# Two-layer transformer backbone with dense feed-forward and routed experts

A Trainium2 kernel in raw Bass, and a series of changes to it. Each change is traced through the code, then its result is given.

The kernel runs a two-layer backbone on five hand-synchronised engine streams. SP streams weight pieces into `raw`, ACT rounds them to float32r high parts in `whi`, DVE subtracts to get the low parts in `wlo`, and PE multiplies both parts and posts `s_mm`. Layer 0 ends in a dense feed-forward: a loop of five 512-column slices and a 256-column remainder, whose down products land in `bank[6]` and `bank[7]` and are added by DVE into `A`. Layer 1 routes 256 tokens to eight experts; each expert gathers up to 128 tokens through `bank[2]` and `bank[3]`, runs seven slices, and scatters back through the same two banks into `yacc`. A second pass over the experts runs only if some expert holds more than 128 tokens, and counted semaphores order the engines against each other.

## The inputs

The reference program's inputs, by name, type and shape:

~~~text
x: float32 [1, 256, 1024]
c: float32 [1, 1024]
ctx: float32 [1, 256, 1024]
c_ctx: float32 [1024]
w_mod: float32 [2, 1024, 6144]
b_mod: float32 [2, 6144]
norm_g: float32 [2, 4, 1024]
w_in: float32 [2, 1024, 3328]
sinks: float32 [2, 8]
w_att_o: float32 [2, 512, 1024]
pool_w: float32 [2, 4, 128, 128]
pool_scale: float32 [2, 512]
w_pool_o: float32 [2, 512, 1024]
w_out: float32 [2, 1024, 1024]
w_ffn_gate: float32 [1, 1024, 2816]
w_ffn_up: float32 [1, 1024, 2816]
w_ffn_down: float32 [1, 2816, 1024]
w_router: float32 [1, 1024, 8]
b_router: float32 [1, 8]
w_exp_gate: float32 [1, 8, 1024, 3584]
w_exp_up: float32 [1, 8, 1024, 3584]
w_exp_down: float32 [1, 8, 3584, 1024]
~~~

## The kernel

This version passes the check below. Parts that the changes do not touch are left out, as marked.

~~~python
from contextlib import ExitStack
import numpy as np
import concourse.bass as bass
from concourse import mybir
F32 = mybir.dt.float32
F32R = mybir.dt.float32r
I32 = mybir.dt.int32
ALU = mybir.AluOpType
ACT = mybir.ActivationFunctionType
AX_X = mybir.AxisListType.X
P = 128
D = 1024
KT = D // P
L = 256
LB = L // P
DEPTH = 2
HD, NH, NKV = 64, 8, 2
QC = NH // NKV
ATT = NH * HD
GRID_W, ROPE_BASE, WINDOW = 64, 10000.0, 128
POOL_WINDOWS = (2, 4, 8, 16)
NG = len(POOL_WINDOWS)
N_MOD = 6
MCH = N_MOD * D // 512
MT = N_MOD * KT
D_FF, D_EXP, NE = 2816, 3584, 8
EPS, NEG = 1e-6, -1e30
FFULL = D_FF // 512
FREM = D_FF - FFULL * 512
XS = D_EXP // 512
XU = 6 * XS
KVC, PC, GC = ATT, ATT + 2 * NKV * HD, ATT + 2 * NKV * HD + 512
(LG, T1, T2, RK, RK2, F1, F2, SEL, M8, DIF, EXD, DNR, W1, W2, CW, POS, POSM, CNT, FLAG, CURG, CURS, CURW) = np.cumsum(
    [0, 16, 128, 128, 16, 16, 16, 16, 16, 16, 2, 2, 2, 2, 2, 16, 16, 16, 8, 2, 2, 2]).tolist()
V_G, V_PS, V_BM = 2 * KT, 2 * KT + DEPTH * 4 * KT, 2 * KT + DEPTH * 4 * KT + DEPTH * NG
V_ALL = V_BM + DEPTH * MT
K_ID, K_TRI, K_IO, K_JLT, K_COS, K_SIN, K_MASK = 0, 128, 256, 384, 448, 576, 704
K_ALL = K_MASK + LB * 2 * L
def constants():
# ... lines 40 to 47 left out
    for b in range(LB):
        pos = t[b * P:(b + 1) * P]
        for axis, at in enumerate((pos // GRID_W, pos % GRID_W)):
# ... lines 51 to 53 left out
            k[:, c0:c0 + 2 * half] = np.tile(np.cos(ang), 2)
# ... lines 55 to 63 left out
def weight_plan(w):
    plan = []
    def piece(name, src, rows, width, groups):
        plan.append((name, src.rearrange("(j p) n -> p j n", p=P), rows, width, groups))
    def pair(name, m, c, groups):
        for k0 in (0, 4):
            piece(name, m[k0 * P:(k0 + 4) * P, c:c + 512], 4, 512, groups)
    for l in range(DEPTH):
        nb = 2 * LB if l + 1 < DEPTH else LB
        wi = w["w_in"][l]
        def mod(m):
            pair(f"m{m}.{l}", w["w_mod"][l], m * 512, 1)
# ... lines 76 to 96 left out
        if l == 0:
            for f in range(FFULL):
                c = f * 512
                pair(f"fg{f}", w["w_ffn_gate"][0], c, nb)
                pair(f"fu{f}", w["w_ffn_up"][0], c, nb)
                for n in range(2):
                    piece(f"fd{f}.{n}", w["w_ffn_down"][0][c:c + 512, n * 512:(n + 1) * 512], 4, 512, nb)
            c = FFULL * 512
            piece("fgr", w["w_ffn_gate"][0][:, c:], 8, FREM, nb)
            piece("fur", w["w_ffn_up"][0][:, c:], 8, FREM, nb)
            piece("fdr", w["w_ffn_down"][0][c:, :], 2, D, 2 * nb)
    return plan
def backbone(nc, x, c, ctx, c_ctx, w_mod, b_mod, norm_g, w_in, sinks, w_att_o, pool_w, pool_scale,
# ... lines 110 to 113 left out
    NU = len(plan)
# ... lines 115 to 120 left out
    GM = before[NU]
    FN = first["fg0"]
    es = ExitStack()
    with es:
        def sb(name, shape, dt=F32):
            return es.enter_context(nc.sbuf_tensor(name, shape, dt))
# ... lines 127 to 129 left out
        X = sb("X", [P, 2 * LB, D])
        K = sb("K", [P, K_ALL])
        ones = sb("ones", [P, P])
        VT = sb("VT", [P, V_ALL])
# ... lines 134 to 138 left out
        SC = [sb(f"SC{i}", [P, KT, 2]) for i in range(2)]
        GG = [sb(f"GG{i}", [P, KT, 2]) for i in range(2)]
# ... lines 141 to 156 left out
        def at(name, kb, shape, dt=F32):
            return nc.alloc_sbuf_tensor_at(name, shape, dt, offset=base + int(kb * 1024))
        hTh = at("hTh", 0, [P, KT, 512], F32R)
        hTl = at("hTl", 16, [P, KT, 512], F32R)
        A = at("A", 32, [P, 2 * LB, D])
# ... lines 162 to 173 left out
        V = at("V", r1 + 42, [P, 2 * LB, P])
# ... lines 175 to 177 left out
        PT = at("PT", r1 + 49, [P, 2, 4, P])
# ... lines 179 to 189 left out
        xn = A[:, 0:LB, :]
        yacc = A[:, LB:2 * LB, :]
        xgm = at("xgm", 0, [P, KT, P])
        xgh = at("xgh", r1, [P, KT, P], F32R)
# ... lines 194 to 202 left out
        bank = [es.enter_context(nc.psum_tensor(f"bank{i}", [P, 512], F32)) for i in range(8)]
        def sem(name):
            return es.enter_context(nc.semaphore(name))
# ... lines 206 to 253 left out
        s_ah = sem("att_high")
        s_al = sem("att_low")
        s_ao = sem("att_gated")
        s_pl = sem("pooled")
        s_plc = sem("pooled_copied")
        s_mx = sem("pool_mixed")
        s_mxh = sem("pool_high")
        s_mxl = sem("pool_low")
        s_g1 = sem("gate1_sigmoid")
        s_po = sem("pool_gated")
        s_mg = sem("merged")
        s_mgt = sem("merged_transposed")
        s_mgh = sem("merged_high")
        s_mgl = sem("merged_low")
        s_y = sem("y_copied")
        s_dg = sem("diag_ready")
        s_gb = sem("gain_rows")
        s_ys = sem("y_scaled")
        s_xu = sem("x_updated")
        s_z = sem("zeroed")
        s_si = sem("silu_ready")
        s_hid = sem("hidden_ready")
        s_ht = sem("hidden_transposed")
        s_h2h = sem("hidden_high")
        s_h2l = sem("hidden_low")
        s_da = sem("down_added")
        s_wr = sem("router_high")
        s_wrl = sem("router_low")
        s_lg = sem("logits_psum")
        s_rt = sem("router_steps")
        s_rx = sem("router_exp")
        s_cnt = sem("counts_psum")
        s_flag = sem("flag_ready")
        s_gat = sem("gather_matrix")
        s_gsc = sem("scatter_weights")
        s_gst = sem("scatter_transposed")
        s_gsc2 = sem("scatter_copied")
        s_cur = sem("expert_columns")
        s_xg = sem("gathered")
        s_xgm = sem("gathered_modulated")
        s_xgh = sem("gathered_high")
        s_xgl = sem("gathered_low")
        s_ysl = sem("yslot_copied")
        s_sc = sem("scattered")
        s_sca = sem("scatter_added")
        s_moe = sem("experts_done")
        s_out = sem("out_stored")
# ... lines 301 to 305 left out
        R_SEL = 17
        R_DIF = 4
        H0 = 4 * (FFULL + 1)
        def blocks(l):
            return 2 * LB if l + 1 < DEPTH else LB
        def units_of(l):
            return [(s, h, b) for s in range(blocks(l) // LB) for h in range(NH) for b in range(LB)]
# ... lines 313 to 319 left out
        def _(sp):
# ... lines 321 to 323 left out
            while n < NU:
                if n == FN:
                    with sp.Fori(0, FFULL) as f:
                        for j in range(6):
                            m = w_ffn_gate[0] if j < 2 else w_ffn_up[0] if j < 4 else w_ffn_down[0]
# ... lines 329 to 333 left out
                            sp.dma_start(raw[(FN + j) % 3][:, :].rearrange("p (j n) -> p j n", j=4),
                                         src.rearrange("(j p) n -> p j n", p=P)).then_inc(s_raw[(FN + j) % 3], 16)
                    n += 6 * FFULL
                    continue
                _, src, rows, width, _ = plan[n]
# ... lines 339 to 350 left out
                def up(kind, f):
                    m = (w_exp_gate if kind < 2 else w_exp_up)[0].rearrange("e d f -> (e d) f")
                    return m[bass.ds(e * D + (kind % 2) * 512, 512), bass.ds(f * 512, 512)]
                def down(h, f):
                    m = w_exp_down[0].rearrange("e f d -> (e f) d")
                    return m[bass.ds(e * D_EXP + f * 512, 512), h * 512:h * 512 + 512]
# ... lines 357 to 398 left out
        def _(act):
# ... lines 400 to 405 left out
            def ahead(n):
                if n + 2 < NU:
                    split(n + 2)
# ... lines 409 to 416 left out
            def squares(i, src):
                nb = norm_nb[i]
                for t in range(nb):
                    if i + t:
                        act.wait_ge(s_sq, norm_at[i] + t)
                    act.activation(junk[:, :], src(t), ACT.Square, accum_out=ssq[:, t:t + 1]).then_inc(s_sq, 1)
                act.wait_ge(s_sq, norm_at[i] + nb)
                if i:
                    act.wait_ge(s_rs, i)
                act.activation(sdev[:, 0:nb], ssq[:, 0:nb], ACT.Sqrt, bias=epst[:, 0:1], scale=1.0 / D).then_inc(s_sd, 1)
            def build(i, bi, streams):
                if i == 0:
                    act.wait_ge(s_x, 32)
                else:
                    act.wait_ge(s_xu, xu_at[i])
                squares(i, lambda t: X[:, t, :])
                for k in range(KT):
                    act.wait_ge(s_hm, hm_at[bi] + streams * (k + 1))
                    w = streams * L
                    act.activation(hTh[:, k, 0:w], hmod[:, k % 2, 0:w], ACT.Copy).then_inc(s_hh, 1)
# ... lines 437 to 444 left out
            for l in range(DEPTH):
# ... lines 446 to 537 left out
                if l == 0:
                    with act.Fori(0, FFULL) as f:
                        def split_f(j):
                            s = (FN + j) % 3
                            act.wait_ge(s_raw[s], 16 * ((FN + j) // 3 + 1) + f * 32)
                            act.wait_ge(s_mm, before[FN] + 4 * (j - 2) + f * 24)
                            act.activation(whi[s][:, :], raw[s][:, :], ACT.Copy).then_inc(s_hi, 1)
                        for j in range(6):
# ... lines 546 to 555 left out
                                split_f(j + 2)
                            else:
                                split_f(j + 2)
                            if j == 4:
                                for t in range(2, 4):
                                    act.wait_ge(s_ht, t + 1 + f * 4)
                                    act.activation(h2h[:, t, :, :].rearrange("p j t -> p (j t)"), bank[2 + t][:, :],
                                                   ACT.Copy).then_inc(s_h2h, 1)
                    n = FN + 6 * FFULL
                    ahead(n)
                    for t in range(4):
                        act.wait_ge(s_mm, before[n] + t + 1)
                        act.activation(sg[:, t, 0:FREM], bank[t][:, 0:FREM], ACT.Silu).then_inc(s_si, 1)
                    ahead(n + 1)
                    for t in range(4):
                        act.wait_ge(s_ht, 4 * FFULL + t + 1)
                        act.activation(h2h[:, t, 0:FREM // P, :].rearrange("p j t -> p (j t)"),
                                       bank[4 + t % 2][:, 0:FREM], ACT.Copy).then_inc(s_h2h, 1)
                    ahead(n + 2)
                    act.wait_ge(s_da, 8 * (FFULL + 1))
                    squares(3, lambda t: A[:, t, :])
            act.wait_ge(s_route_in, 16)
            act.activation(wrh[:, :, :], wr[:, :, :], ACT.Copy).then_inc(s_wr, 1)
            act.wait_ge(s_rt, R_DIF)
            act.activation(route[:, EXD:EXD + LB], route[:, DIF:DIF + LB], ACT.Exp).then_inc(s_rx, 1)
            def split_x(E, j, f):
                act.wait_ge(s_raw[j], 16 * ((NU // 3 if j < 3 else 0) + 1) + E * (16 * XS) + f * 16)
                act.wait_ge(s_mm, GM - 2 + j + E * XU + f * 6)
                act.activation(whi[j % 3][:, :], rawm[j][:, :], ACT.Copy).then_inc(s_hi, 1)
            def hidden_x(E, f):
                act.wait_ge(s_ht, H0 + 1 + E * XS + f)
                act.activation(h2hm[:, :, :].rearrange("p j t -> p (j t)"), bank[4][:, :], ACT.Copy).then_inc(s_h2h, 1)
            def gathered(E):
                act.wait_ge(s_xgm, KT * (E + 1))
                act.activation(xgh[:, :, :].rearrange("p k t -> p (k t)"),
                               xgm[:, :, :].rearrange("p k t -> p (k t)"), ACT.Copy).then_inc(s_xgh, 1)
            def expert(b, e, last):
                E = e + b * NE
                split_x(E, 2, 0)
                split_x(E, 3, 0)
                act.wait_ge(s_mm, GM + 2 + E * XU)
                act.activation(sgm[:, :], bank[0][:, :], ACT.Silu).then_inc(s_si, 1)
                split_x(E, 4, 0)
                split_x(E, 5, 0)
                act.wait_ge(s_gst, E + 1)
                act.activation(Sct[:, :], bank[5][:, 0:LB * P], ACT.Copy).then_inc(s_gsc2, 1)
                hidden_x(E, 0)
                def slice_(f):
                    split_x(E, 0, f)
                    split_x(E, 1, f)
                    act.wait_ge(s_mm, GM + E * XU + f * 6)
                    act.activation(sgm[:, :], bank[0][:, :], ACT.Silu).then_inc(s_si, 1)
                    for j in range(2, 6):
                        split_x(E, j, f)
                    hidden_x(E, f)
                with act.Fori(1, XS) as f:
                    slice_(f)
                if not last:
                    gathered(E + 1)
                    split_x(E, 0, XS)
                    split_x(E, 1, XS)
                for h in range(2):
                    if h == 0:
                        act.wait_ge(s_mm, GM + XU + E * XU)
                    act.activation(yslot[:, h * 512:(h + 1) * 512], bank[6 + h][:, :], ACT.Copy).then_inc(s_ysl, 1)
            def expert_pass(b):
                gathered(b * NE)
                with act.Fori(0, NE - 1) as e:
                    expert(b, e, False)
                expert(b, NE - 1, True)
# ... lines 626 to 633 left out
            act.wait_ge(s_moe, 1)
            squares(7, lambda t: yacc[:, t, :])
        @block.vector
        def _(dve):
# ... lines 638 to 642 left out
            def ahead(n):
                if n + 2 < NU:
                    split(n + 2)
# ... lines 646 to 661 left out
            def rms(i):
                dve.wait_ge(s_sd, i + 1)
                dve.reciprocal(rstd[:, 0:norm_nb[i]], sdev[:, 0:norm_nb[i]]).then_inc(s_rs, 1)
                dve.wait_ge(s_rs, i + 1)
            def build(i, bi, streams, which):
                rms(i)
                for t in range(norm_nb[i]):
                    dve.tensor_scalar(A[:, t, :], X[:, t, :], rstd[:, t:t + 1], None, ALU.mult).then_inc(s_xn, 1)
                dve.wait_ge(s_col, col_of[bi])
                for k in range(KT + 1):
                    if k < KT:
                        dve.wait_ge(s_tr, KT * bi + k + 1)
                        if k >= 2:
                            dve.wait_ge(s_h, KT * bi + k - 1)
                        for s in range(streams):
                            dve.tensor_scalar(hmod[:, k % 2, s * L:(s + 1) * L], bank[4 + k % 2][:, s * L:(s + 1) * L],
                                              SC[which][:, k, s:s + 1], modT[:, 24 * which + k, s:s + 1],
                                              ALU.mult, ALU.add).then_inc(s_hm, 1)
                    if k:
                        dve.wait_ge(s_hh, KT * bi + k)
                        w = streams * L
                        dve.tensor_tensor(hTl[:, k - 1, 0:w], hmod[:, (k - 1) % 2, 0:w],
                                          hTh[:, k - 1, 0:w].bitcast(F32), ALU.subtract).then_inc(s_h, 1)
# ... lines 685 to 738 left out
            for l in range(DEPTH):
# ... lines 740 to 772 left out
                def scale_scores(a):
# ... lines 774 to 785 left out
                    dve.wait_ge(s_sm, u + 1)
                    dve.tensor_reduce(negmax0[:, u % 2:u % 2 + 1], Pb[:, u % 2, 0:kw], AX_X, ALU.max,
                                      negate=True).then_inc(s_nm0, 1)
                    dve.wait_ge(s_nm0, u + 1)
# ... lines 790 to 863 left out
                    dve.wait_ge(s_mgh, KT * l + k + 1)
                    dve.tensor_tensor(hTl[:, k, 0:nb * P], bank[4 + k % 2][:, 0:nb * P],
                                      hTh[:, k, 0:nb * P].bitcast(F32), ALU.subtract).then_inc(s_mgl, 1)
                dve.wait_ge(s_col, 4 * l + 4)
                gain_diag(0, streams)
                for h in range(2):
                    n = first[f"o{h}.{l}"]
                    ahead(n)
                    ahead(n + 1)
                    for t in range(nb):
                        dve.wait_ge(s_mm, before[n + 1] + t + 1)
                        dve.tensor_copy(A[:, t, h * 512:(h + 1) * 512], bank[t][:, :]).then_inc(s_y, 1)
                add_normed(4 * l + 1, lambda t: A[:, t, :])
                dve.wait_ge(s_gb, gb_at[4 * l + 1] + streams)
                gain_diag(1, streams)
                dve.wait_ge(s_xu, xu_at[4 * l + 2])
                build(4 * l + 2, 2 * l + 1, streams, 1)
                if l == 0:
                    dve.wait_ge(s_tr, 2 * KT)
                    dve.memset(A[:, :, :], 0.0).then_inc(s_z, 1)
                    dve.wait_ge(s_z, 1)
                    def add_down(q, f, h, t, src, c):
                        dve.wait_ge(s_mm, before[FN] + 16 + q + 1 + f * 24)
                        dve.tensor_tensor(A[:, t, c:c + 512], A[:, t, c:c + 512], src, ALU.add).then_inc(s_da, 1)
                    with dve.Fori(0, FFULL) as f:
                        def split_f(j):
                            s = (FN + j) % 3
                            dve.wait_ge(s_hi, FN + j + 1 + f * 6)
                            dve.tensor_tensor(wlo[s][:, :], raw[s][:, :], whi[s][:, :].bitcast(F32),
                                              ALU.subtract).then_inc(s_lo, 1)
                        def gate_f(t):
                            dve.wait_ge(s_mm, before[FN] + 12 + t + 1 + f * 24)
                            dve.wait_ge(s_si, t + 1 + f * 4)
                            dve.tensor_tensor(sg[:, t, :], bank[t][:, :], sg[:, t, :], ALU.mult).then_inc(s_hid, 1)
                        def low_f(t):
                            dve.wait_ge(s_h2h, t + 1 + f * 4)
                            dve.tensor_tensor(h2l[:, t, :, :].rearrange("p j t -> p (j t)"), bank[4 + t % 2][:, :],
                                              h2h[:, t, :, :].bitcast(F32).rearrange("p j t -> p (j t)"),
                                              ALU.subtract).then_inc(s_h2l, 1)
                        for j in range(4):
                            split_f(j + 2)
                        gate_f(0)
                        gate_f(1)
                        low_f(0)
                        gate_f(2)
                        low_f(1)
                        gate_f(3)
                        split_f(6)
                        low_f(2)
                        for q in range(8):
                            if q == 4:
                                split_f(7)
                            dve.wait_ge(s_da, q + f * 8)
                            add_down(q, f, q // 4, q % 4, bank[6 + q % 2][:, :], (q // 4) * 512)
                            if q == 0:
                                low_f(3)
                    n = FN + 6 * FFULL
                    ahead(n)
                    ahead(n + 1)
                    for t in range(4):
                        dve.wait_ge(s_mm, before[n + 1] + t + 1)
                        dve.wait_ge(s_si, 4 * FFULL + t + 1)
                        dve.tensor_tensor(sg[:, t, 0:FREM], bank[t][:, 0:FREM], sg[:, t, 0:FREM],
                                          ALU.mult).then_inc(s_hid, 1)
                        dve.wait_ge(s_h2h, 4 * FFULL + t + 1)
                        dve.tensor_tensor(h2l[:, t, 0:FREM // P, :].rearrange("p j t -> p (j t)"),
                                          bank[4 + t % 2][:, 0:FREM],
                                          h2h[:, t, 0:FREM // P, :].bitcast(F32).rearrange("p j t -> p (j t)"),
                                          ALU.subtract).then_inc(s_h2l, 1)
                    ahead(n + 2)
                    for q in range(8):
                        dve.wait_ge(s_mm, before[n + 2] + q + 1)
                        dve.wait_ge(s_da, 8 * FFULL + q)
                        dve.tensor_tensor(A[:, q // 2, (q % 2) * 512:(q % 2 + 1) * 512],
                                          A[:, q // 2, (q % 2) * 512:(q % 2 + 1) * 512], bank[6 + q % 2][:, :],
                                          ALU.add).then_inc(s_da, 1)
                    add_normed(3, lambda t: A[:, t, :])
            step = [0]
            def R(c, w=LB * NE):
                return route[:, c:c + w]
            def R3(c):
                return route[:, c:c + LB * NE].rearrange("p (b e) -> p b e", b=LB)
            def did(ins):
                step[0] += 1
                ins.then_inc(s_rt, 1)
                dve.wait_ge(s_rt, step[0])
            dve.wait_ge(s_wr, 1)
            dve.tensor_tensor(wrl[:, :, :], wr[:, :, :], wrh[:, :, :].bitcast(F32), ALU.subtract).then_inc(s_wrl, 1)
            dve.wait_ge(s_lg, 1)
            did(dve.tensor_tensor(R3(LG), bank[0][:, 0:LB * NE].rearrange("p (b e) -> p b e", b=LB),
                                  brB[:, None, :].to_broadcast([P, LB, NE]), ALU.add))
            for b in range(LB):
                did(dve.max(route[:, M8 + 8 * b:M8 + 8 * b + 8], route[:, LG + NE * b:LG + NE * (b + 1)]))
            did(dve.tensor_tensor(R(DIF, LB), route[:, M8 + 1:M8 + 10:8], route[:, M8:M8 + 9:8], ALU.subtract))
            assert step[0] == R_DIF
# ... lines 959 to 967 left out
                did(dve.tensor_tensor(t1, t1, t2, ALU.add))
                did(dve.tensor_reduce(route[:, RK + NE * b:RK + NE * (b + 1)], t1, AX_X, ALU.add))
            did(dve.tensor_scalar(R(F1), R(RK), 0.0, None, ALU.is_equal))
            did(dve.tensor_scalar(R(F2), R(RK), 1.0, None, ALU.is_equal))
            did(dve.tensor_tensor(R(SEL), R(F1), R(F2), ALU.add))
            assert step[0] == R_SEL
            dve.wait_ge(s_rx, 1)
            did(dve.tensor_scalar(R(DNR, LB), R(EXD, LB), 1.0, None, ALU.add))
            did(dve.reciprocal(R(W1, LB), R(DNR, LB)))
            did(dve.tensor_tensor(R(W2, LB), R(EXD, LB), R(W1, LB), ALU.mult))
            for f, w in ((F1, W1), (F2, W2)):
                did(dve.tensor_tensor(R3(f), R3(f), route[:, w:w + LB, None].to_broadcast([P, LB, NE]), ALU.mult))
            did(dve.tensor_tensor(R(CW), R(F1), R(F2), ALU.add))
            dve.wait_ge(s_cnt, 1)
            did(dve.scalar_tensor_tensor(R(POS), bank[1][:, 0:LB * NE], 1.0, R(SEL), ALU.add, ALU.mult))
            did(dve.tensor_scalar(R(POSM), R(POS), -1.0, None, ALU.add))
            did(dve.tensor_reduce(R(CNT, 1), bank[1][:, LB * NE:LB * NE + NE], AX_X, ALU.max))
            dve.tensor_scalar(R(FLAG, 1).bitcast(I32), R(CNT, 1), float(P), None, ALU.is_gt).then_inc(s_flag, 1)
            dve.wait_ge(s_flag, 1)
            dve.memset(yacc[:, :, :], 0.0).then_inc(s_z, 1)
            dve.wait_ge(s_z, 2)
            def split_x(E, j, f):
                dve.wait_ge(s_hi, NU + j + 1 + E * XU + f * 6)
                dve.tensor_tensor(wlo[j % 3][:, :], rawm[j][:, :], whi[j % 3][:, :].bitcast(F32),
                                  ALU.subtract).then_inc(s_lo, 1)
            def columns_of(src, e, out):
                v = src.rearrange("p (b e) -> p b e", b=LB)
                return dve.tensor_copy(out, v[:, :, e:e + 1] if isinstance(e, int) else v[:, :, bass.ds(e, 1)])
            def gather_matrix(b, e, E):
                columns_of(R(POSM), e, route[:, CURG:CURG + LB, None]).then_inc(s_cur, 1)
                dve.wait_ge(s_cur, E * 3 + 1)
                for t in range(LB):
                    dve.tensor_scalar(Gat[:, t, :], K[:, K_IO:K_IO + P], float(b * P), route[:, CURG + t:CURG + t + 1],
                                      ALU.add, ALU.is_equal).then_inc(s_gat, 1)
            def gathered(E):
                for k in range(KT):
                    dve.wait_ge(s_xg, 2 * E + k // 4 + 1)
                    dve.tensor_scalar(xgm[:, k, :], bank[2 + k // 4][:, (k % 4) * P:(k % 4 + 1) * P],
                                      SC[1][:, k, 0:1], modT[:, 3 * KT + k, 0:1], ALU.mult, ALU.add).then_inc(s_xgm, 1)
            def gathered_low(E):
                dve.wait_ge(s_xgh, E + 1)
                dve.tensor_tensor(xgl[:, :, :].rearrange("p k t -> p (k t)"), xgm[:, :, :].rearrange("p k t -> p (k t)"),
                                  xgh[:, :, :].bitcast(F32).rearrange("p k t -> p (k t)"), ALU.subtract).then_inc(s_xgl, 1)
            def expert(b, e, last):
                E = e + b * NE
                split_x(E, 2, 0)
                split_x(E, 3, 0)
                dve.wait_ge(s_gst, E)
                columns_of(R(POSM), e, route[:, CURS:CURS + LB, None]).then_inc(s_cur, 1)
                columns_of(R(CW), e, route[:, CURW:CURW + LB, None]).then_inc(s_cur, 1)
                dve.wait_ge(s_cur, 3 + E * 3)
                for t in range(LB):
                    dve.tensor_scalar(Gsc[:, t, :], K[:, K_IO:K_IO + P], float(b * P), route[:, CURS + t:CURS + t + 1],
                                      ALU.add, ALU.is_equal).then_inc(s_gsc, 1)
                    dve.wait_ge(s_gsc, 2 * t + 1 + E * 4)
                    dve.tensor_scalar(Gsc[:, t, :], Gsc[:, t, :], route[:, CURW + t:CURW + t + 1], None,
                                      ALU.mult).then_inc(s_gsc, 1)
                split_x(E, 4, 0)
                split_x(E, 5, 0)
                def gate_x(f, up):
                    dve.wait_ge(s_mm, up)
                    dve.wait_ge(s_si, H0 + 1 + E * XS + f)
                    dve.tensor_tensor(sgm[:, :], bank[1][:, :], sgm[:, :], ALU.mult).then_inc(s_hid, 1)
                def low_x(f):
                    dve.wait_ge(s_h2h, H0 + 1 + E * XS + f)
                    dve.tensor_tensor(h2lm[:, :, :].rearrange("p j t -> p (j t)"), bank[4][:, :],
                                      h2hm[:, :, :].bitcast(F32).rearrange("p j t -> p (j t)"),
                                      ALU.subtract).then_inc(s_h2l, 1)
                gate_x(0, GM + 4 + E * XU)
                low_x(0)
                with dve.Fori(1, XS) as f:
                    for j in range(4):
                        split_x(E, j, f)
                    split_x(E, 4, f)
                    gate_x(f, GM + 2 + E * XU + f * 6)
                    split_x(E, 5, f)
                    low_x(f)
                if not last:
                    gather_matrix(b, e + 1, E + 1)
                    gathered(E + 1)
                    split_x(E, 0, XS)
                    gathered_low(E + 1)
                    split_x(E, 1, XS)
                for q in range(2 * LB):
                    dve.wait_ge(s_sc, q + 1 + E * 4)
                    t, h = q // 2, q % 2
                    dve.tensor_tensor(yacc[:, t, h * 512:(h + 1) * 512], yacc[:, t, h * 512:(h + 1) * 512],
                                      bank[2 + q % 2][:, :], ALU.add).then_inc(s_sca, 1)
                    dve.wait_ge(s_sca, q + 1 + E * 4)
            def expert_pass(b):
                gather_matrix(b, 0, b * NE)
                gathered(b * NE)
                gathered_low(b * NE)
                with dve.Fori(0, NE - 1) as e:
                    expert(b, e, False)
                expert(b, NE - 1, True)
            split_x(0, 0, 0)
            split_x(0, 1, 0)
            expert_pass(0)
            with dve.If(dve.value_load(route[0:1, FLAG:FLAG + 1].bitcast(I32), min_val=0, max_val=1) > 0):
                split_x(NE, 0, 0)
                split_x(NE, 1, 0)
                expert_pass(1)
            dve.memset(den[:, :], 0.0).then_inc(s_moe, 1)
            add_normed(7, lambda t: yacc[:, t, :])
        @block.tensor
        def _(pe):
            def product(out, hi, lo, wh, wl, start, stop):
# ... lines 1076 to 1078 left out
            def group(slot, rows, width, out, hi, lo, start, stop, col=0, w=None):
                w = w or width
                for j in range(rows):
                    c = j * width + col
                    mm = product(out, hi(j), lo(j), whi[slot][:, c:c + w], wlo[slot][:, c:c + w],
                                 start and j == 0, stop and j == rows - 1)
                mm.then_inc(s_mm, 1)
            def hT(k0, t):
                return ((lambda j: hTh[:, k0 + j, t * P:(t + 1) * P]), (lambda j: hTl[:, k0 + j, t * P:(t + 1) * P]))
# ... lines 1088 to 1117 left out
            def build(i, bi):
                for k in range(KT):
                    if k >= 2:
                        pe.wait_ge(s_hm, hm_at[bi] + (norm_nb[i] // LB) * (k - 1))
                    for t in range(norm_nb[i]):
                        if k == 0:
                            pe.wait_ge(s_xn, xn_at[i] + t + 1)
                        mm = pe.transpose(bank[4 + k % 2][:, t * P:(t + 1) * P], A[:, t, k * P:(k + 1) * P], ident)
                    mm.then_inc(s_tr, 1)
            def gain_rows(i, streams):
                for s in range(streams):
                    pe.wait_ge(s_dg, gb_at[i] + s + 1)
                    for k in range(KT):
                        mm = pe.matmul(bank[4 + 2 * s + k // 4][:, (k % 4) * P:(k % 4 + 1) * P], ones[:, :],
                                       diag[:, s, k, :], start=True, stop=True)
                    mm.then_inc(s_gb, 1)
# ... lines 1134 to 1140 left out
            for l in range(DEPTH):
# ... lines 1142 to 1216 left out
                def br(j, t):
                    return brh[:, j, t * P:(t + 1) * P], brl[:, j, t * P:(t + 1) * P]
# ... lines 1219 to 1263 left out
                    if k >= 2:
                        pe.wait_ge(s_mgl, KT * l + k - 1)
                    for t in range(nb):
                        if k in (0, 4):
                            pe.wait_ge(s_mg, g0 + (k // 4) * nb + t + 1)
                        mm = pe.transpose(bank[4 + k % 2][:, t * P:(t + 1) * P], A[:, t, k * P:(k + 1) * P], ident)
                    mm.then_inc(s_mgt, 1)
                pe.wait_ge(s_mgl, KT * (l + 1))
                project(first[f"o0.{l}"], nb)
                project(first[f"o1.{l}"], nb, lambda t: pe.wait_ge(s_y, g0 + t + 1))
                pe.wait_ge(s_md, MCH * (l + 1))
                gain_rows(4 * l + 1, streams)
                pe.wait_ge(s_ys, 2 * xu_at[4 * l + 2])
                build(4 * l + 2, 2 * l + 1)
                pe.wait_ge(s_h, KT * (2 * l + 2))
                if l == 0:
                    pe.wait_ge(s_y, 2 * nb)
                    def hidden_t(t, f, tiles):
                        pe.wait_ge(s_hid, t + 1 + f * 4)
                        pe.wait_ge(s_h2l, (t - 1 if t >= 2 else 0) + f * 4)
                        for j in range(tiles):
                            mm = pe.transpose(bank[4 + t % 2][:, j * P:(j + 1) * P], sg[:, t, j * P:(j + 1) * P], ident)
                        mm.then_inc(s_ht, 1)
                    def h2(t):
                        return (lambda j: h2h[:, t, j, :]), (lambda j: h2l[:, t, j, :])
                    with pe.Fori(0, FFULL) as f:
                        for j in range(4):
                            pe.wait_ge(s_lo, FN + j + 1 + f * 6)
                            for t in range(4):
                                if j == 2:
                                    pe.wait_ge(s_si, t + 1 + f * 4)
                                if j == 3 and t == 2:
                                    hidden_t(0, f, 4)
                                if j == 3 and t == 3:
                                    hidden_t(1, f, 4)
                                hi, lo = hT(4 * (j % 2), t)
                                group((FN + j) % 3, 4, 512, bank[t][:, :], hi, lo, j % 2 == 0, j % 2 == 1)
                        for h in range(2):
                            pe.wait_ge(s_lo, FN + 4 + h + 1 + f * 6)
                            for t in range(4):
                                q = 4 * h + t
                                if h == 0:
                                    pe.wait_ge(s_h2l, t + 1 + f * 4)
                                pe.wait_ge(s_da, (q - 1 if q >= 2 else 0) + f * 8)
                                hi, lo = h2(t)
                                group((FN + 4 + h) % 3, 4, 512, bank[6 + q % 2][:, :], hi, lo, True, True)
                                if h == 0 and t < 2:
                                    hidden_t(2 + t, f, 4)
                    n = FN + 6 * FFULL
                    project(n, 4)
                    project(n + 1, 4, lambda t: pe.wait_ge(s_si, 4 * FFULL + t + 1))
                    for t in range(4):
                        hidden_t(t, FFULL, FREM // P)
                    pe.wait_ge(s_lo, n + 3)
                    for q in range(8):
                        t, h = q // 2, q % 2
                        pe.wait_ge(s_h2l, 4 * FFULL + t + 1)
                        pe.wait_ge(s_da, 8 * FFULL + max(q - 1, 0))
                        hi, lo = h2(t)
                        group((n + 2) % 3, FREM // P, D, bank[6 + q % 2][:, :], hi, lo, True, True, col=h * 512, w=512)
                    pe.wait_ge(s_h2l, H0)
                    pe.wait_ge(s_da, 8 * FFULL + 8)
                    gain_rows(3, streams)
                    pe.wait_ge(s_ys, 16)
            pe.wait_ge(s_wrl, 1)
            pe.wait_ge(s_y, 12)
            for b in range(LB):
                for k in range(KT):
                    hi, lo = hTh[:, k, b * P:(b + 1) * P], hTl[:, k, b * P:(b + 1) * P]
                    o = bank[0][:, b * NE:(b + 1) * NE]
                    product(o, hi, lo, wrh[:, k, :], wrl[:, k, :], k == 0, False)
                    mm = pe.matmul(o, lo, wrl[:, k, :], start=False, stop=k == KT - 1)
            mm.then_inc(s_lg, 1)
            pe.wait_ge(s_rt, R_SEL)
            tri = K[:, K_TRI:K_TRI + P]
            s0, s1 = route[:, SEL:SEL + NE], route[:, SEL + NE:SEL + 2 * NE]
            pe.matmul(bank[1][:, 0:NE], tri, s0, start=True, stop=True)
            pe.matmul(bank[1][:, NE:2 * NE], tri, s1, start=True, stop=False)
            pe.matmul(bank[1][:, NE:2 * NE], ones[:, :], s0, start=False, stop=True)
            pe.matmul(bank[1][:, 2 * NE:3 * NE], ones[:, :], s0, start=True, stop=False)
            pe.matmul(bank[1][:, 2 * NE:3 * NE], ones[:, :], s1, start=False, stop=True).then_inc(s_cnt, 1)
            def gather(E, added):
                pe.wait_ge(s_gat, 2 + E * 2)
                pe.wait_ge(s_sca, added)
                for k in range(KT):
                    for t in range(LB):
                        mm = pe.matmul(bank[2 + k // 4][:, (k % 4) * P:(k % 4 + 1) * P], A[:, t, k * P:(k + 1) * P],
                                       Gat[:, t, :], start=t == 0, stop=t == LB - 1)
                    if k % 4 == 3:
                        mm.then_inc(s_xg, 1)
            def expert(b, e, last):
                E = e + b * NE
                def gate_up(f, j0, p0):
                    for j in range(4):
                        pe.wait_ge(s_lo, NU + p0 + j + 1 + E * XU + f * 6)
                        k0 = 4 * (j % 2)
                        group((j0 + j) % 3, 4, 512, bank[j // 2][:, :], lambda i: xgh[:, k0 + i, :],
                              lambda i: xgl[:, k0 + i, :], j % 2 == 0, j % 2 == 1)
                def hidden_t(f):
                    pe.wait_ge(s_hid, H0 + 1 + E * XS + f)
                    for j in range(4):
                        mm = pe.transpose(bank[4][:, j * P:(j + 1) * P], sgm[:, j * P:(j + 1) * P], ident)
                    mm.then_inc(s_ht, 1)
                def down(f, p0, start, stop):
                    for h in range(2):
                        pe.wait_ge(s_lo, NU + p0 + h + 1 + E * XU + f * 6)
                        if h == 0:
                            pe.wait_ge(s_h2l, H0 + E * XS + f)
                        if start:
                            pe.wait_ge(s_ysl, E * 2)
                        group((p0 + h) % 3, 4, 512, bank[6 + h][:, :],
                              lambda i: h2hm[:, i, :], lambda i: h2lm[:, i, :], start, stop)
                pe.wait_ge(s_xgl, E + 1)
                gate_up(0, 0, 0)
                pe.wait_ge(s_gsc, 4 + E * 4)
                for t in range(LB):
                    mm = pe.transpose(bank[5][:, t * P:(t + 1) * P], Gsc[:, t, :], ident)
                mm.then_inc(s_gst, 1)
                hidden_t(0)
                gate_up(1, 1, -2)
                down(1, 2, True, False)
                hidden_t(1)
                with pe.Fori(2, XS) as f:
                    gate_up(f, 1, -2)
                    down(f, 2, False, False)
                    hidden_t(f)
                if not last:
                    gather(E + 1, E * 4)
                down(XS, -2, False, True)
                pe.wait_ge(s_gsc2, E + 1)
                pe.wait_ge(s_ysl, 2 + E * 2)
                if not last:
                    pe.wait_ge(s_xgm, KT * 2 + E * KT)
                for q in range(2 * LB):
                    t, h = q // 2, q % 2
                    pe.wait_ge(s_sca, (q - 1 if q >= 2 else 0) + E * 4)
                    pe.matmul(bank[2 + q % 2][:, :], Sct[:, t * P:(t + 1) * P], yslot[:, h * 512:(h + 1) * 512],
                              start=True, stop=True).then_inc(s_sc, 1)
            def expert_pass(b):
                gather(b * NE, b * NE * 4)
                with pe.Fori(0, NE - 1) as e:
                    expert(b, e, False)
                expert(b, NE - 1, True)
            expert_pass(0)
            pe.wait_ge(s_flag, 1)
            with pe.If(pe.value_load(route[0:1, FLAG:FLAG + 1].bitcast(I32), min_val=0, max_val=1) > 0):
                expert_pass(1)
            pe.wait_ge(s_h2l, H0 + XS * NE)
            gain_rows(7, 1)
_INS = ["x", "c", "ctx", "c_ctx", "w_mod", "b_mod", "norm_g", "w_in", "sinks", "w_att_o", "pool_w", "pool_scale",
        "w_pool_o", "w_out", "w_ffn_gate", "w_ffn_up", "w_ffn_down", "w_router", "b_router",
        "w_exp_gate", "w_exp_up", "w_exp_down"]
def kernel(**inputs):
    import numpy as _np
    import concourse.bacc as _bacc
    from concourse import mybir as _mybir
    from concourse.bass_utils import run_bass_kernel_spmd as _run
    nc = _bacc.Bacc("TRN2", target_bir_lowering=False, num_devices=1)
    k_const, k_pool = constants()
# ... lines 1423 to 1425 left out
    for name, a in given.items():
        a = _np.ascontiguousarray(a)
        arrays[f"in_{name}_dram"] = a
        args.append(nc.dram_tensor(f"in_{name}_dram", a.shape, _mybir.dt.from_np(a.dtype), kind="ExternalInput").ap())
    args.append(nc.dram_tensor("out_0_dram", (1, L, D), _mybir.dt.float32, kind="ExternalOutput").ap())
# ... lines 1431 to 1434 left out
~~~

## The check

Each version is built for the chip and then run in the instruction-level simulator with its race detector on. The run must end, and the outputs must be finite and agree with the reference within bounds. A version can fail by a data race (a PSUM bank conflict among them), a semaphore race, a deadlock, NaN or inf, wrong values, a read of memory that it has not written, or a refusal by the build. The simulator fills memory that was never written with NaN and refuses most reads of bytes that still belong to an earlier tile.

## Change 1, to the kernel above

~~~diff
--- before.py
+++ after.py
@@ -270,7 +270,6 @@
         s_gb = sem("gain_rows")
         s_ys = sem("y_scaled")
         s_xu = sem("x_updated")
-        s_z = sem("zeroed")
         s_si = sem("silu_ready")
         s_hid = sem("hidden_ready")
         s_ht = sem("hidden_transposed")
@@ -572,7 +571,7 @@
                         act.activation(h2h[:, t, 0:FREM // P, :].rearrange("p j t -> p (j t)"),
                                        bank[4 + t % 2][:, 0:FREM], ACT.Copy).then_inc(s_h2h, 1)
                     ahead(n + 2)
-                    act.wait_ge(s_da, 8 * (FFULL + 1))
+                    act.wait_ge(s_da, 8 * (FFULL + 1) + 1)
                     squares(3, lambda t: A[:, t, :])
             act.wait_ge(s_route_in, 16)
             act.activation(wrh[:, :, :], wr[:, :, :], ACT.Copy).then_inc(s_wr, 1)
@@ -880,8 +879,7 @@
                 build(4 * l + 2, 2 * l + 1, streams, 1)
                 if l == 0:
                     dve.wait_ge(s_tr, 2 * KT)
-                    dve.memset(A[:, :, :], 0.0).then_inc(s_z, 1)
-                    dve.wait_ge(s_z, 1)
+                    dve.memset(A[:, :, :], 0.0).then_inc(s_da, 1)
                     def add_down(q, f, h, t, src, c):
                         dve.wait_ge(s_mm, before[FN] + 16 + q + 1 + f * 24)
                         dve.tensor_tensor(A[:, t, c:c + 512], A[:, t, c:c + 512], src, ALU.add).then_inc(s_da, 1)
@@ -984,8 +982,8 @@
             did(dve.tensor_reduce(R(CNT, 1), bank[1][:, LB * NE:LB * NE + NE], AX_X, ALU.max))
             dve.tensor_scalar(R(FLAG, 1).bitcast(I32), R(CNT, 1), float(P), None, ALU.is_gt).then_inc(s_flag, 1)
             dve.wait_ge(s_flag, 1)
-            dve.memset(yacc[:, :, :], 0.0).then_inc(s_z, 1)
-            dve.wait_ge(s_z, 2)
+            dve.memset(yacc[:, :, :], 0.0).then_inc(s_sca, 1)
+            dve.wait_ge(s_sca, 1)
             def split_x(E, j, f):
                 dve.wait_ge(s_hi, NU + j + 1 + E * XU + f * 6)
                 dve.tensor_tensor(wlo[j % 3][:, :], rawm[j][:, :], whi[j % 3][:, :].bitcast(F32),
@@ -1012,7 +1010,6 @@
                 E = e + b * NE
                 split_x(E, 2, 0)
                 split_x(E, 3, 0)
-                dve.wait_ge(s_gst, E)
                 columns_of(R(POSM), e, route[:, CURS:CURS + LB, None]).then_inc(s_cur, 1)
                 columns_of(R(CW), e, route[:, CURW:CURW + LB, None]).then_inc(s_cur, 1)
                 dve.wait_ge(s_cur, 3 + E * 3)
@@ -1053,7 +1050,7 @@
                     t, h = q // 2, q % 2
                     dve.tensor_tensor(yacc[:, t, h * 512:(h + 1) * 512], yacc[:, t, h * 512:(h + 1) * 512],
                                       bank[2 + q % 2][:, :], ALU.add).then_inc(s_sca, 1)
-                    dve.wait_ge(s_sca, q + 1 + E * 4)
+                    dve.wait_ge(s_sca, q + 2 + E * 4)
             def expert_pass(b):
                 gather_matrix(b, 0, b * NE)
                 gathered(b * NE)
@@ -1280,7 +1277,8 @@
                     pe.wait_ge(s_y, 2 * nb)
                     def hidden_t(t, f, tiles):
                         pe.wait_ge(s_hid, t + 1 + f * 4)
-                        pe.wait_ge(s_h2l, (t - 1 if t >= 2 else 0) + f * 4)
+                        if t >= 2:
+                            pe.wait_ge(s_h2l, t - 1 + f * 4)
                         for j in range(tiles):
                             mm = pe.transpose(bank[4 + t % 2][:, j * P:(j + 1) * P], sg[:, t, j * P:(j + 1) * P], ident)
                         mm.then_inc(s_ht, 1)
@@ -1304,7 +1302,7 @@
                                 q = 4 * h + t
                                 if h == 0:
                                     pe.wait_ge(s_h2l, t + 1 + f * 4)
-                                pe.wait_ge(s_da, (q - 1 if q >= 2 else 0) + f * 8)
+                                pe.wait_ge(s_da, (q if q >= 2 else 1) + f * 8)
                                 hi, lo = h2(t)
                                 group((FN + 4 + h) % 3, 4, 512, bank[6 + q % 2][:, :], hi, lo, True, True)
                                 if h == 0 and t < 2:
@@ -1318,11 +1316,11 @@
                     for q in range(8):
                         t, h = q // 2, q % 2
                         pe.wait_ge(s_h2l, 4 * FFULL + t + 1)
-                        pe.wait_ge(s_da, 8 * FFULL + max(q - 1, 0))
+                        pe.wait_ge(s_da, 8 * FFULL + max(q, 1))
                         hi, lo = h2(t)
                         group((n + 2) % 3, FREM // P, D, bank[6 + q % 2][:, :], hi, lo, True, True, col=h * 512, w=512)
                     pe.wait_ge(s_h2l, H0)
-                    pe.wait_ge(s_da, 8 * FFULL + 8)
+                    pe.wait_ge(s_da, 8 * FFULL + 9)
                     gain_rows(3, streams)
                     pe.wait_ge(s_ys, 16)
             pe.wait_ge(s_wrl, 1)
@@ -1369,8 +1367,6 @@
                         pe.wait_ge(s_lo, NU + p0 + h + 1 + E * XU + f * 6)
                         if h == 0:
                             pe.wait_ge(s_h2l, H0 + E * XS + f)
-                        if start:
-                            pe.wait_ge(s_ysl, E * 2)
                         group((p0 + h) % 3, 4, 512, bank[6 + h][:, :],
                               lambda i: h2hm[:, i, :], lambda i: h2lm[:, i, :], start, stop)
                 pe.wait_ge(s_xgl, E + 1)
@@ -1388,7 +1384,7 @@
                     down(f, 2, False, False)
                     hidden_t(f)
                 if not last:
-                    gather(E + 1, E * 4)
+                    gather(E + 1, 1 + E * 4)
                 down(XS, -2, False, True)
                 pe.wait_ge(s_gsc2, E + 1)
                 pe.wait_ge(s_ysl, 2 + E * 2)
@@ -1396,11 +1392,11 @@
                     pe.wait_ge(s_xgm, KT * 2 + E * KT)
                 for q in range(2 * LB):
                     t, h = q // 2, q % 2
-                    pe.wait_ge(s_sca, (q - 1 if q >= 2 else 0) + E * 4)
+                    pe.wait_ge(s_sca, (q if q >= 2 else 1) + E * 4)
                     pe.matmul(bank[2 + q % 2][:, :], Sct[:, t * P:(t + 1) * P], yslot[:, h * 512:(h + 1) * 512],
                               start=True, stop=True).then_inc(s_sc, 1)
             def expert_pass(b):
-                gather(b * NE, b * NE * 4)
+                gather(b * NE, 1 + b * NE * 4)
                 with pe.Fori(0, NE - 1) as e:
                     expert(b, e, False)
                 expert(b, NE - 1, True)
~~~

The change drops s_z, counts the two zeroing memsets on s_da and s_sca with most waits on these raised by one, and removes DVE's s_gst wait, the s_ysl wait in down and a partial s_h2l wait. Two things are to be checked: whether the memset of A lands before the first add_down reads A, and whether Gsc, bank[6] and bank[7] are rewritten only after their readers finish.

The memset of `A` now posts `s_da`, and at f = 0, q = 0 DVE's `dve.wait_ge(s_da, q + f * 8)` asks for 0. `add_down` then waits for `s_mm` at `before[FN] + 16 + 1`, posted by PE's first down group. PE starts that group behind `(q if q >= 2 else 1) + f * 8` = 1, which only the memset can supply, so the add follows the memset through PE.

In the loop the add of q - 2 brings `s_da` to 8f + q, PE's count for q >= 2; q = 0 and 1 wait for 8f + 1, every earlier trip's add; the remainder's `8 * FFULL + max(q, 1)` counts alike. For `hidden_t` at t < 2, PE already waited for 4f low parts at t = 3 of the previous trip. In the experts PE waits `s_ysl` at `2 + E * 2` ahead of the scatters, so the next `down` starts behind the copies. The scatters also wait for `s_gsc2`, posted by ACT behind `act.wait_ge(s_gst, E + 1)`, and DVE waits for all four `s_sc` counts before the next expert's `Gsc`. Every rewrite follows its reader.

Verdict: it passes the check.

Result: the version passed the check.

## Change 2, to the kernel above

~~~diff
--- before.py
+++ after.py
@@ -1053,7 +1053,7 @@
                     t, h = q // 2, q % 2
                     dve.tensor_tensor(yacc[:, t, h * 512:(h + 1) * 512], yacc[:, t, h * 512:(h + 1) * 512],
                                       bank[2 + q % 2][:, :], ALU.add).then_inc(s_sca, 1)
-                    dve.wait_ge(s_sca, q + 1 + E * 4)
+                    dve.wait_ge(s_sca, q + 2 + E * 4)
             def expert_pass(b):
                 gather_matrix(b, 0, b * NE)
                 gathered(b * NE)
~~~

The change raises by one the s_sca count that the vector engine waits for after each add into yacc, and leaves every other use of s_sca as printed. Two things are to be checked: whether s_sca can reach q + 2 + E * 4 by the increments issued ahead of that wait, and whether every add into yacc has landed before squares and add_normed read yacc.

Here the memset of `yacc` still posts `s_z`, so `s_sca` is raised only by the adds. In expert 0 PE's scatters for q = 0 and 1 need a count of 0, and DVE, with `s_sc` at 1, runs the add for q = 0. That takes `s_sca` from 0 to 1. The next wait asks for 0 + 2 + 0 * 4 = 2, and the second increment belongs to the add for q = 1, which stands behind this wait in the same DVE stream.

PE issues the scatter for q = 2, which needs 1, and parks at q = 3, which needs 2. ACT parks in expert 1 at `split_x(E, 3, 0)`, which needs `s_mm` at GM + 43; that group is queued behind PE's scatter. DVE waits for itself, and the others wait for DVE.

`squares(7, ...)` starts behind `act.wait_ge(s_moe, 1)`, posted by `dve.memset(den[:, :], 0.0)` after all experts. DVE never reaches that line, so neither reader of `yacc` runs; the program stops in expert 0, one count short.

Verdict: it deadlocks.

Result: the version deadlocked.

~~~text
DeadlockException: Deadlock detected!
simulate(): machine quiescent with 10 timeline(s) still parked — deadlock:
  Core 0: DVE waits for an instruction of its own.
  The program has branches, so an instruction said to be still to come may never run.
  Core 0: DVE is stuck at I-4268 (EventSemaphore, just before kernel.py:1054): scatter_added (Sem197) is 1 and must be >= 2. DVE I-4264 (TensorTensor, kernel.py:1054) adds 1 on each pass of its loop, and DVE is stuck in that loop at I-4268; 15 more instructions would add to it.
  Core 0: PE is stuck at I-9139 (Matmult, kernel.py:1400): scatter_added (Sem197) is 1 and must be >= 2. DVE I-4264 (TensorTensor, kernel.py:1054) adds 1 on each pass of its loop, and DVE is stuck in that loop at I-4268; 15 more instructions would add to it.
[cut]
~~~

## Change 3, on top of change 1

~~~diff
--- before.py
+++ after.py
@@ -911,7 +911,7 @@
                         for q in range(8):
                             if q == 4:
                                 split_f(7)
-                            dve.wait_ge(s_da, q + f * 8)
+                            dve.wait_ge(s_da, q + 1 + f * 8)
                             add_down(q, f, q // 4, q % 4, bank[6 + q % 2][:, :], (q // 4) * 512)
                             if q == 0:
                                 low_f(3)
@@ -931,7 +931,7 @@
                     ahead(n + 2)
                     for q in range(8):
                         dve.wait_ge(s_mm, before[n + 2] + q + 1)
-                        dve.wait_ge(s_da, 8 * FFULL + q)
+                        dve.wait_ge(s_da, 8 * FFULL + q + 1)
                         dve.tensor_tensor(A[:, q // 2, (q % 2) * 512:(q % 2 + 1) * 512],
                                           A[:, q // 2, (q % 2) * 512:(q % 2 + 1) * 512], bank[6 + q % 2][:, :],
                                           ALU.add).then_inc(s_da, 1)
@@ -1367,6 +1367,8 @@
                         pe.wait_ge(s_lo, NU + p0 + h + 1 + E * XU + f * 6)
                         if h == 0:
                             pe.wait_ge(s_h2l, H0 + E * XS + f)
+                        if start:
+                            pe.wait_ge(s_ysl, E * 2)
                         group((p0 + h) % 3, 4, 512, bank[6 + h][:, :],
                               lambda i: h2hm[:, i, :], lambda i: h2lm[:, i, :], start, stop)
                 pe.wait_ge(s_xgl, E + 1)
@@ -1384,7 +1386,7 @@
                     down(f, 2, False, False)
                     hidden_t(f)
                 if not last:
-                    gather(E + 1, 1 + E * 4)
+                    gather(E + 1, E * 4)
                 down(XS, -2, False, True)
                 pe.wait_ge(s_gsc2, E + 1)
                 pe.wait_ge(s_ysl, 2 + E * 2)
~~~

The change raises by one the vector engine's s_da waits before the feed-forward adds, restores the s_ysl wait in down, and lowers by one the s_sca count passed to gather for the next expert. Two things are to be checked: whether the previous expert's last read of bank[3] ends before gather rewrites it, and whether each raised s_da count is reached by the memset and earlier adds alone.

`bank[3]` is last read for expert E - 1 by the add of q = 3. `gather(E + 1, E * 4)` now asks for the memset plus 4E - 1 adds, which leaves that add out. DVE itself, however, waits after it for `q + 2` + 4(E - 1) = 4E + 1, the full count, before it enters `expert` for E. Only then does it write `Gsc` and post `s_gsc`, and PE passes `pe.wait_ge(s_gsc, 4 + E * 4)` before it reaches the gather. The gather's own `s_gat` wait is fed by DVE later still. At E = 0, and in a second pass at E = 8, the nearest earlier reader is `gathered(E)`, which precedes the `s_xgl` count PE waited for. The read ends first.

Before the add of q in trip f, DVE has issued one memset, 8f adds of earlier trips and q adds of this one: q + 1 + 8f, the count now asked. The remainder asks for 40 + q + 1, against 1 + 40 + q issued. No wait needs its own add. The restored `s_ysl` count E * 2 equals 2 + (E - 1) * 2, which PE met before expert E - 1's scatters.

Verdict: it passes the check.

Result: the version passed the check.

## Change 4, on top of change 3

~~~diff
--- before.py
+++ after.py
@@ -1367,8 +1367,6 @@
                         pe.wait_ge(s_lo, NU + p0 + h + 1 + E * XU + f * 6)
                         if h == 0:
                             pe.wait_ge(s_h2l, H0 + E * XS + f)
-                        if start:
-                            pe.wait_ge(s_ysl, E * 2)
                         group((p0 + h) % 3, 4, 512, bank[6 + h][:, :],
                               lambda i: h2hm[:, i, :], lambda i: h2lm[:, i, :], start, stop)
                 pe.wait_ge(s_xgl, E + 1)
@@ -1386,7 +1384,7 @@
                     down(f, 2, False, False)
                     hidden_t(f)
                 if not last:
-                    gather(E + 1, E * 4)
+                    gather(E + 1, 1 + E * 4)
                 down(XS, -2, False, True)
                 pe.wait_ge(s_gsc2, E + 1)
                 pe.wait_ge(s_ysl, 2 + E * 2)
~~~

The change removes the s_ysl wait at the start of each expert's accumulation in down, and raises the s_sca count passed to gather for the next expert from E * 4 to 1 + E * 4. Two things are to be checked: whether the copies into yslot have read bank[6] and bank[7] before down restarts them, and whether s_sca reaches 1 + E * 4 without needing work queued behind that gather.

ACT ends expert E - 1 with two copies into `yslot`, from `bank[6]` and `bank[7]`, each posting `s_ysl`; after them the count is 2E. PE, still in expert E - 1, passes `pe.wait_ge(s_ysl, 2 + E * 2)`, which is 2 + (E - 1) * 2 = 2E there, ahead of its scatters. `down(1, 2, True, False)` of expert E lies later in the same PE stream, so both copies have finished before either bank restarts. For E = 0 the removed line asked for 0 and ordered nothing.

The count 1 + E * 4 consists of the memset of `yacc` and four adds for each of the experts 0 to E - 1. At E = 0 the memset alone supplies 1, and DVE issues it before any expert. For larger E the last add needs `s_sc` at 4E, posted by expert E - 1's scatters, and PE issued those before starting expert E. DVE also issues these adds before it enters `expert` for E. Nothing behind `gather(E + 1, 1 + E * 4)` is needed, and the count covers expert E - 1's last read of `bank[3]`.

Verdict: it passes the check.

Result: the version passed the check.

## Change 5, on top of change 3

~~~diff
--- before.py
+++ after.py
@@ -1050,7 +1050,7 @@
                     t, h = q // 2, q % 2
                     dve.tensor_tensor(yacc[:, t, h * 512:(h + 1) * 512], yacc[:, t, h * 512:(h + 1) * 512],
                                       bank[2 + q % 2][:, :], ALU.add).then_inc(s_sca, 1)
-                    dve.wait_ge(s_sca, q + 2 + E * 4)
+                    dve.wait_ge(s_sca, q + 1 + E * 4)
             def expert_pass(b):
                 gather_matrix(b, 0, b * NE)
                 gathered(b * NE)
@@ -1367,8 +1367,6 @@
                         pe.wait_ge(s_lo, NU + p0 + h + 1 + E * XU + f * 6)
                         if h == 0:
                             pe.wait_ge(s_h2l, H0 + E * XS + f)
-                        if start:
-                            pe.wait_ge(s_ysl, E * 2)
                         group((p0 + h) % 3, 4, 512, bank[6 + h][:, :],
                               lambda i: h2hm[:, i, :], lambda i: h2lm[:, i, :], start, stop)
                 pe.wait_ge(s_xgl, E + 1)
@@ -1386,7 +1384,7 @@
                     down(f, 2, False, False)
                     hidden_t(f)
                 if not last:
-                    gather(E + 1, E * 4)
+                    gather(E + 1, 1 + E * 4)
                 down(XS, -2, False, True)
                 pe.wait_ge(s_gsc2, E + 1)
                 pe.wait_ge(s_ysl, 2 + E * 2)
~~~

The change lowers by one the s_sca wait after each add into yacc, removes the s_ysl wait in down, and raises by one the s_sca count passed to gather for the next expert. Two things are to be checked: whether the copies into yslot have read bank[6] and bank[7] before down restarts them, and whether the last add into yacc lands before s_moe lets squares read yacc.

The copies into `yslot` read `bank[6]` and `bank[7]` and post `s_ysl` twice per expert. Expert E - 1's scatters on PE stand behind `pe.wait_ge(s_ysl, 2 + E * 2)`, a count of 2E for that expert, and expert E's `down(1, 2, True, False)` comes later in the PE stream. Both reads are over before the restart. `gather(E + 1, 1 + E * 4)` likewise waits for the memset and all 4E earlier adds by itself.

After the add of q the full count is 1 + 4E + q + 1, and the wait now asks one less. The last add of expert 7 brings 33 and DVE waits for 32, so that add is not waited for. `s_moe` is attached to `dve.memset(den[:, :], 0.0)`, a later DVE instruction. The Trainium skill's PSUM page states that the VectorE queue is strict FIFO and that an engine-attached update fires on completion, and its VectorE page states that one intervening DVE op removes a stale read. The `den` memset stands between, and `squares(7, ...)` reads only behind `s_moe`. Repeated adds into one slice are four adds apart, inside the lowered count.

Verdict: it passes the check.

Result: the version passed the check.
